# Rework of the last expert quad's tail: down-weight loading, PSUM placement, residual accumulation, and final norm and output order

A Trainium2 kernel in Tile, reviewed for correctness before it was run.

## The reference

~~~python
import jax, jax.numpy as jnp
from jax import lax
import numpy as np
D_MODEL = 1024
BATCH = 1
SEQ = 512
DEPTH = 1
CHUNK = 64
ATT_HEADS = 8
HEAD_DIM = 64
ATT_WIDTH = ATT_HEADS * HEAD_DIM
LRU_WIDTH = D_MODEL - ATT_WIDTH
LRU_BLOCKS = 8
LRU_BLOCK_DIM = LRU_WIDTH // LRU_BLOCKS
CONV_WIDTH = 4
LRU_C = 8.0
Q_BLOCK = 128
N_GROUPS = 4
EXPERTS_PER_GROUP = 8
TOP_K_INNER = 2
D_EXPERT = 256
RMS_EPS = 1e-6
IN_SIZES = (ATT_WIDTH, ATT_WIDTH, ATT_WIDTH, ATT_HEADS, LRU_WIDTH, LRU_WIDTH)
IN_COLS = sum(IN_SIZES)
kernel_name = 'hymba_fox_rglru_hmoe_block'
def rmsnorm(x, g):
    xf = x.astype(jnp.float32)
    inv = lax.rsqrt(jnp.mean(xf * xf, axis=-1, keepdims=True) + RMS_EPS)
    return (xf * inv * g.astype(jnp.float32)).astype(x.dtype)
def forgetting_attention(q, k, v, log_f):
    b, s, h, dh = q.shape
    c = jnp.cumsum(log_f, axis=1).transpose(0, 2, 1)
    n_blk = s // Q_BLOCK
    q_blk = q.reshape(b, n_blk, Q_BLOCK, h, dh).transpose(1, 0, 2, 3, 4)
    c_blk = c.reshape(b, h, n_blk, Q_BLOCK).transpose(2, 0, 1, 3)
    starts = jnp.arange(n_blk, dtype=jnp.int32) * Q_BLOCK
    k_pos = jnp.arange(s, dtype=jnp.int32)
    scale = HEAD_DIM ** -0.5
    def one_block(args):
        qb, cb, start = args
        logits = jnp.einsum('bqhd,bkhd->bhqk', qb, k, preferred_element_type=jnp.float32) * scale
        decay = cb[..., :, None] - c[..., None, :]
        q_pos = start + jnp.arange(Q_BLOCK, dtype=jnp.int32)
        causal = k_pos[None, :] <= q_pos[:, None]
        logits = jnp.where(causal, logits + decay, -1e30)
        p = jax.nn.softmax(logits, axis=-1)
        return jnp.einsum('bhqk,bkhd->bqhd', p.astype(v.dtype), v)
    out = lax.map(one_block, (q_blk, c_blk, starts))
    return out.transpose(1, 0, 2, 3, 4).reshape(b, s, h * dh)
def causal_depthwise_conv(x, w, bias):
    s = x.shape[1]
    xp = jnp.pad(x, ((0, 0), (CONV_WIDTH - 1, 0), (0, 0)))
    out = bias + w[0] * xp[:, 0:s]
    for tap in range(1, CONV_WIDTH):
        out = out + w[tap] * xp[:, tap:tap + s]
    return out
def block_diag_linear(x, w, b):
    xb = x.reshape(x.shape[:-1] + (LRU_BLOCKS, LRU_BLOCK_DIM))
    y = jnp.einsum('bsni,nij->bsnj', xb, w) + b
    return y.reshape(x.shape)
def rg_lru(x, w_a, b_a, w_x, b_x, lam):
    r = jax.nn.sigmoid(block_diag_linear(x, w_a, b_a)).astype(jnp.float32)
    i = jax.nn.sigmoid(block_diag_linear(x, w_x, b_x))
    log_a = -LRU_C * r * jax.nn.softplus(-lam.astype(jnp.float32))
    a = jnp.exp(log_a)
    mult = jnp.sqrt(-jnp.expm1(2.0 * log_a))
    u = mult * (i * x).astype(jnp.float32)
    def combine(left, right):
        a_l, u_l = left
        a_r, u_r = right
        return a_r * a_l, a_r * u_l + u_r
    _, hseq = lax.associative_scan(combine, (a, u), axis=1)
    return hseq.astype(x.dtype)
def hierarchical_moe(t, w_group, b_group, w_inner, b_inner, w_gate, w_up, w_down):
    group_p = jax.nn.softmax((t @ w_group + b_group).astype(jnp.float32), axis=-1)
    g_w, g_idx = lax.top_k(group_p, 1)
    inner_all = jnp.einsum('nd,gde->nge', t, w_inner) + b_inner
    inner_logits = jnp.take_along_axis(inner_all, g_idx[:, :, None], axis=1)[:, 0]
    inner_p = jax.nn.softmax(inner_logits.astype(jnp.float32), axis=-1)
    e_w, e_idx = lax.top_k(inner_p, TOP_K_INNER)
    e_w = e_w / jnp.sum(e_w, axis=-1, keepdims=True)
    expert_w = jnp.sum(jax.nn.one_hot(e_idx, EXPERTS_PER_GROUP, dtype=jnp.float32) * e_w[..., None], axis=1)
    combine = (g_w[:, :, None]
               * jax.nn.one_hot(g_idx[:, 0], N_GROUPS, dtype=jnp.float32)[:, :, None]
               * expert_w[:, None, :]).astype(t.dtype)
    y = jnp.zeros_like(t)
    for g in range(N_GROUPS):
        hg = jax.nn.silu(jnp.einsum('nd,edf->nef', t, w_gate[g])) * jnp.einsum('nd,edf->nef', t, w_up[g])
        y = y + jnp.einsum('nef,efd->nd', hg * combine[:, g, :, None], w_down[g])
    return y
def setup_inputs(seed: int = 0) -> dict:
    key = jax.random.key(seed)
    ks = jax.random.split(key, 24)
    nrm = jax.random.normal
    L, D, G, E, F = DEPTH, D_MODEL, N_GROUPS, EXPERTS_PER_GROUP, D_EXPERT
    a0 = jax.random.uniform(ks[10], (L, LRU_WIDTH), minval=0.9, maxval=0.999)
    sig = a0 ** (1.0 / LRU_C)
    lam = jnp.log(sig) - jnp.log1p(-sig)
    return {
        'x': nrm(ks[0], (BATCH, SEQ, D), jnp.float32),
        'mix_norm': 1.0 + 0.05 * nrm(ks[1], (L, D), jnp.float32),
        'w_in': nrm(ks[2], (L, D, IN_COLS), jnp.float32) * D ** -0.5,
        'b_forget': jnp.linspace(1.0, 6.0, ATT_HEADS, dtype=jnp.float32) + 0.1 * nrm(ks[3], (L, ATT_HEADS), jnp.float32),
        'conv_w': nrm(ks[4], (L, CONV_WIDTH, LRU_WIDTH), jnp.float32) * CONV_WIDTH ** -0.5,
        'conv_b': 0.02 * nrm(ks[5], (L, LRU_WIDTH), jnp.float32),
        'w_a': nrm(ks[6], (L, LRU_BLOCKS, LRU_BLOCK_DIM, LRU_BLOCK_DIM), jnp.float32) * LRU_BLOCK_DIM ** -0.5,
        'b_a': 0.02 * nrm(ks[7], (L, LRU_BLOCKS, LRU_BLOCK_DIM), jnp.float32),
        'w_x': nrm(ks[8], (L, LRU_BLOCKS, LRU_BLOCK_DIM, LRU_BLOCK_DIM), jnp.float32) * LRU_BLOCK_DIM ** -0.5,
        'b_x': 0.02 * nrm(ks[9], (L, LRU_BLOCKS, LRU_BLOCK_DIM), jnp.float32),
        'lru_lambda': lam,
        'w_out': nrm(ks[11], (L, D, D), jnp.float32) * D ** -0.5,
        'ffn_norm': 1.0 + 0.05 * nrm(ks[12], (L, D), jnp.float32),
        'w_group': nrm(ks[13], (L, D, G), jnp.float32) * D ** -0.5,
        'b_group': 0.01 * nrm(ks[14], (L, G), jnp.float32),
        'w_inner': nrm(ks[15], (L, G, D, E), jnp.float32) * D ** -0.5,
        'b_inner': 0.01 * nrm(ks[16], (L, G, E), jnp.float32),
        'w_gate': nrm(ks[17], (L, G, E, D, F), jnp.float32) * D ** -0.5,
        'w_up': nrm(ks[18], (L, G, E, D, F), jnp.float32) * D ** -0.5,
        'w_down': nrm(ks[19], (L, G, E, F, D), jnp.float32) * F ** -0.5,
        'final_norm': 1.0 + 0.05 * nrm(ks[20], (D,), jnp.float32),
    }
def reference(x, mix_norm, w_in, b_forget, conv_w, conv_b, w_a, b_a, w_x, b_x, lru_lambda,
              w_out, ffn_norm, w_group, b_group, w_inner, b_inner, w_gate, w_up, w_down, final_norm):
    b, s, d = x.shape
    split_points = [int(v) for v in np.cumsum(IN_SIZES)[:-1]]
    for l in range(DEPTH):
        h = rmsnorm(x, mix_norm[l])
        z = h @ w_in[l]
        q, k, v, f_logit, gate_in, rec_in = jnp.split(z, split_points, axis=-1)
        log_f = jax.nn.log_sigmoid(f_logit.astype(jnp.float32) + b_forget[l].astype(jnp.float32))
        att = forgetting_attention(q.reshape(b, s, ATT_HEADS, HEAD_DIM),
                                   k.reshape(b, s, ATT_HEADS, HEAD_DIM),
                                   v.reshape(b, s, ATT_HEADS, HEAD_DIM), log_f)
        rec = causal_depthwise_conv(rec_in, conv_w[l], conv_b[l])
        rec = rg_lru(rec, w_a[l], b_a[l], w_x[l], b_x[l], lru_lambda[l])
        lru_out = rec * jax.nn.gelu(gate_in, approximate=True)
        x = x + jnp.concatenate([att, lru_out], axis=-1) @ w_out[l]
        h2 = rmsnorm(x, ffn_norm[l]).reshape(b * s, d)
        y = hierarchical_moe(h2, w_group[l], b_group[l], w_inner[l], b_inner[l],
                             w_gate[l], w_up[l], w_down[l])
        x = x + y.reshape(b, s, d)
    return rmsnorm(x, final_norm)
_drawn_inputs = setup_inputs
def setup_inputs(seed=0):
    import zlib
    import numpy as np
    out = dict(_drawn_inputs(seed))
    spreads = {}
    factors = {'b_a': 29.923, 'b_x': 6.488, 'b_group': 3.851, 'b_inner': 3.699}
    for name, (base, spread) in spreads.items():
        noise = np.random.default_rng([zlib.crc32(name.encode()), seed]).standard_normal(out[name].shape)
        drawn = base * np.exp(spread * noise) if base else spread * noise
        out[name] = __import__('jax').numpy.asarray(drawn.astype(out[name].dtype))
    for name, factor in factors.items():
        out[name] = (out[name] * factor).astype(out[name].dtype)
    return out
~~~

## The kernel before

This version passed the check below.

Parts that the change does not touch are left out, as marked.

~~~python
from contextlib import ExitStack
import concourse.bass as bass
import concourse.tile as tile
from concourse import mybir
from concourse._compat import with_exitstack
from concourse.masks import make_identity
F32 = mybir.dt.float32
F32R = mybir.dt.float32r
BF16 = mybir.dt.bfloat16
F16 = mybir.dt.float16
I32 = mybir.dt.int32
AF = mybir.ActivationFunctionType
ALU = mybir.AluOpType
AX = mybir.AxisListType
PSUM = bass.MemoryType.PSUM
P = 128
D = 1024
T = 512
NT = T // P
KT = D // P
NH = 8
DH = 64
NG = 4
EG = 8
NE = NG * EG
NS = NE - EG
F = 256
CAP = 32
EPS = 1e-6
H2S = 2.0 ** 16
CS = 2.0 ** 15
C1 = 2.0 ** 11
NRING = 12
SLOT = 2080
NRING_M = 4
NRING_B = 2
FLEX = "22222213311010010100010001034021512"
URGENT = "00010000000212103031111211002103020"
PIN_FROM = 28
FIRST = "00 01 02 03 04 05 rank 06 07 gather gather 10 11 sort gather 12 13 weights gather"
LOG1P = [1.0 / (2 * k + 1) for k in range(1, 8)]
@with_exitstack
def block_kernel(ctx, tc, x, mix_norm, w_in, b_forget, conv_w, conv_b, w_a, b_a, w_x, b_x, lru_lambda,
                 w_out, ffn_norm, w_group, b_group, w_inner, b_inner, w_gate, w_up, w_down, final_norm, out):
    nc = tc.nc
    def pool(name, bufs=1, **kw):
        return tc.alloc_tile_pool(name=name, bufs=bufs, reuse_waits="tile", **kw)
# ... lines 48 to 54 left out
    def mm3(out_, lhs, rhs, start, stop):
# ... lines 56 to 58 left out
        mm(out_, al, bh, False, stop)
    def tr(out_, in_, n=P):
        pin(nc.tensor.transpose(out=out_, in_=in_, identity=ident[0:n, 0:n]))
    def tt(out_, a, b, op):
        return pin(nc.vector.tensor_tensor(out=out_, in0=a, in1=b, op=op), 2)
    def ts(out_, a, s1, op0, s2=None, op1=ALU.bypass):
        pin(nc.vector.tensor_scalar(out=out_, in0=a, scalar1=s1, scalar2=s2, op0=op0, op1=op1), 2)
    def stt(out_, a, s, b, op0, op1):
# ... lines 67 to 69 left out
    def act(out_, in_, func, **kw):
        pin(nc.scalar.activation(out=out_, in_=in_, func=func, **kw), 2)
    def split(hi, lo, src, eng=None):
        act(hi, src, AF.Copy)
        if eng is None:
            return tt(lo, src, hi.bitcast(F32), ALU.subtract)
        return eng.tensor_tensor(out=lo, in0=src, in1=hi.bitcast(F32), op=ALU.subtract)
    def load(out_, in_):
        return tc.keep_in_program_order(nc.sync.dma_start(out=out_, in_=in_))
    def newton(y, t, v):
# ... lines 80 to 82 left out
    def rsqrt(ssq, seed_act):
        shape = list(ssq.shape)
        v, y, t = (work.tile(shape, F32, name=f"rs_{i}", tag=f"rs_{i}{shape[1]}", bufs=2) for i in range(3))
# ... lines 86 to 95 left out
    def log1p_half(e, tag):
        shape = list(e.shape)
        s, s2, a = (work.tile(shape, F32, name=f"lp_{i}", tag=f"{tag}{i}") for i in range(3))
# ... lines 99 to 116 left out
    def psum(tag):
        return ps.tile([P, 512], F32, name="ps_" + tag, tag=tag, bufs={"mm": 2, "tr": 2, "lg": 3, "pv": 1}[tag])
    def slot(dt=F32):
        return ring.tile([P, SLOT], dt, name="slot", tag="slot")
# ... lines 121 to 124 left out
    def w4(name, shape=None, dt=F32):
        return work.tile(shape or [P, D], dt, name=name, tag="w4", bufs=2)
    def w2(name, shape=None, dt=F32):
        return work.tile(shape or [P, T], dt, name=name, tag="w2", bufs=6)
    def hold8():
        return hold.tile([P, 2048], F32R, name="hold8", tag="hold8")
    xs = keep.tile([P, NT, D], F32, name="xs")
# ... lines 132 to 141 left out
    def load_wv(half, kk):
# ... lines 143 to 145 left out
        return raw
    def split_wv(raw, eng=None):
        w = pair(1040, k=4, c=260)
        split(w[0], w[1], raw, eng)
# ... lines 150 to 153 left out
    eps = keep.tile([P, 1], F32, name="eps")
# ... lines 155 to 157 left out
    warm = small.tile([P, 1], F32, name="warm", bufs=1)
    act(warm, eps, AF.Sqrt)
    ident = keep.tile([P, P], F32, name="ident")
# ... lines 161 to 167 left out
    def norm_x(t):
        ssq = work.tile([P, 1], F32, name="ssq", bufs=2)
# ... lines 170 to 185 left out
    vv = attn.tile([P, NT, 520], F32, name="vv")
# ... lines 187 to 222 left out
    bf_bc = work.tile([P, NH], F32, name="bf_bc", bufs=1)
# ... lines 224 to 238 left out
    identb = work.tile([P, P], BF16, name="identb")
    nc.gpsimd.tensor_copy(out=identb, in_=ident)
    maskb = work.tile([P, P], BF16, name="maskb")
    nc.gpsimd.memset(maskb, 0.0)
    affine(maskb, ALU.is_ge, -1e30, 0, [[-1, P]], 1)
    sel_f = work.tile([P, NH], F32, name="sel_f", bufs=1)
# ... lines 245 to 247 left out
    sel = keep.tile([P, NH], F32R, name="sel")
    nc.gpsimd.tensor_copy(out=sel, in_=sel_f)
    stri = work.tile([P, P], BF16, name="stri")
    nc.gpsimd.memset(stri, 1.0)
    affine(stri, ALU.is_gt, 0.0, 0, [[1, P]], -1)
    onesb = work.tile([P, P], BF16, name="onesb")
# ... lines 254 to 256 left out
    iota1 = keep.tile([P, CAP], F16, name="iota1")
    nc.gpsimd.tensor_copy(out=iota1, in_=iota_f)
    before = work.tile([P, EG, EG], BF16, name="before")
    nc.gpsimd.memset(before, 1.0)
    affine(before, ALU.is_gt, 0.0, 0, [[1, EG], [-1, EG]], 0)
    wr = work.tile([P, KT, NG + NE], F32, name="wr")
# ... lines 263 to 266 left out
    g8 = work.tile([P, KT], F32, name="g8")
    nc.sync.dma_start(out=g8, in_=ffn_norm[0].rearrange("(p k) -> p k", k=KT))
    g8s = keep.tile([P, KT], F32, name="g8s")
    nc.gpsimd.tensor_scalar(out=g8s, in0=g8, scalar1=1.0 / H2S, scalar2=None, op0=ALU.mult)
    nc.gpsimd.tensor_tensor(out=wr, in0=wr, in1=bc(g8, [P, KT, NG + NE], 2), op=ALU.mult)
    br = work.tile([P, NG + NE], F32, name="br")
# ... lines 273 to 280 left out
    def project(w, store, c, parts=1):
# ... lines 282 to 288 left out
        yield
    def run(gen):
        for _ in gen:
            pass
    xc, tr_, ti_ = (hold8().bitcast(F32).rearrange("p (c t) -> p c t", t=T) for _ in range(3))
    par = work.tile([P, 32], F32, name="par", bufs=1)
# ... lines 295 to 339 left out
    qT = attn.tile([P, 4, T], F32, name="qT")
    kS = attn.tile([P, NH, T], F32R, name="kS")
# ... lines 342 to 351 left out
    bh = work.tile([P, 8], F32, name="bh", bufs=1)
    ts(bh, par[:, 20:28], 0.5, ALU.mult)
    el = work.tile([P, 4], F32, name="el", bufs=1)
# ... lines 355 to 357 left out
    s4 = work.tile([P, 4], F32, name="s4", bufs=1)
    ts(s4, par[:, 28:32], 0.0, ALU.min, 4.0, ALU.mult)
    stt(s4, lp, -8.0, s4, ALU.mult, ALU.add)
    ns4 = work.tile([P, 4], F32, name="ns4", bufs=1)
# ... lines 362 to 371 left out
    cneg = attn.tile([P, T], F32R, name="cneg")
    cT = w2("cT", [NH, T])
    cq = work.tile([P, NT, NH], F32, name="cq", bufs=1)
    lf = work.tile([P, NT, NH], F32, name="lf", bufs=1)
    def forget():
        ef = work.tile([P, NT, NH], F32, name="ef", bufs=1)
# ... lines 378 to 447 left out
    qls = [attn.tile([P, 2, P], F32R, name=f"ql{i}", bufs=1) for i in range(2)]
# ... lines 449 to 451 left out
    def stage_q(qb, hp):
        qh = attn.tile([P, 2, P], F32R, name="qh", bufs=2)
# ... lines 454 to 461 left out
    def logits(qb, hd):
# ... lines 463 to 468 left out
        mm(pl[:, 0:n2], ql[:, hh], kS[:, hd, 0:n2], False, False)
        mm(pl[:, 0:n], sel[:, hd:hd + 1].broadcast_to([P, P]), cneg[:, 0:n], False, False)
        mm(pl[:, qb * P:n], identb, maskb, False, True)
        c1 = cq[:, qb, hd:hd + 1]
        nb = attn.tile([P, 1], F32, name="nb", bufs=4)
        sm = attn.tile([P, 1], F32, name="sm", bufs=4)
        nc.vector.reduce_max(out=nb, in_=pl[:, 0:n], axis=AX.X, negate=True)
        ts(nb, nb, c1, ALU.subtract, c1, ALU.add)
        pe = w2("pe")
# ... lines 478 to 483 left out
    def transpose_p(qb, pe):
        n = (qb + 1) * P
        pt = psum("tr")
        for kt in range(qb + 1):
            tr(pt[:, kt * P:(kt + 1) * P], pe[:, kt * P:(kt + 1) * P])
        pT = w2("pT")
        act(pT[:, 0:n], pt[:, 0:n], AF.Copy)
        return pT
    pvs, oTs = {}, {}
    def weigh(qb, hp, pTs):
        if hp == 0:
            pvs[qb] = psum("pv")
        pv = pvs[qb]
        for kt in range(qb + 1):
            for hh in range(2):
                hd = hp * 2 + hh
                mm(pv[hh * DH:(hh + 1) * DH, hp * P:(hp + 1) * P], vv[:, kt, hd * DH:(hd + 1) * DH],
                   pTs[hh][:, kt * P:(kt + 1) * P], kt == 0, kt == qb)
        if hp == 3:
            oT = work.tile([P, 2, 4, P], F32R, name="oT", bufs=1)
            oTs[qb] = [oT[:, i] for i in range(2)]
            split(oTs[qb][0], oTs[qb][1], pv.rearrange("p (c t) -> p c t", t=P))
    def fill_att(qb):
        for n in range(2):
            yield from out_unit(lambda k: [o[:, k, :] for o in oTs[qb]], wa[n], qb, n)
    lg = work.tile([P, NT, NG + NE], F32, name="lg")
    pos1 = keep.tile([P, NT, NG, EG], F16, name="pos1")
    c16 = keep.tile([P, NT, NG, 3, EG], F16, name="c16")
    over = small.tile([P, 2], F32, name="over", bufs=1)
    cnt = [small.tile([P, NS], F32, name=f"cnt{i}", bufs=1) for i in range(2)]
    h2h, h2l, moe = [], [], []
    def fill_router(t):
        ssq = work.tile([P, 1], F32, name="ssq", bufs=2)
        x_kp = xs[:, t, :].rearrange("t (p k) -> t k p", k=KT)
        h2T = w4("h2T", [P, KT, P])
        act(h2T.rearrange("p k t -> p (k t)"), xs[:, t, :], AF.Square, accum_out=ssq)
        for kk in range(2):
            pt = psum("tr")
            for k in range(4):
                tr(pt[:, k * P:(k + 1) * P], x_kp[:, kk * 4 + k, :])
            if kk:
                act(h2T[:, 4:8, :], pt.rearrange("p (k t) -> p k t", t=P), AF.Copy)
            else:
                nc.vector.tensor_copy(out=h2T[:, 0:4, :], in_=pt.rearrange("p (k t) -> p k t", t=P))
        yield
        inv = rsqrt(ssq, False)
        yield
        pr = psum("tr")
        for k in range(KT):
            mm(pr[:, 0:NG + NE], h2T[:, k, :], wr[:, k, :], k == 0, k == KT - 1)
        stt(lg[:, t, :], pr[:, 0:NG + NE], inv[:, 0:1], br, ALU.mult, ALU.add)
        yield
        invs = (moe[0] if t == 3 else work).tile([P, 1], F32, name="invs", bufs=1 if t == 3 else 2)
# ... lines 537 to 540 left out
        if t == 0:
            c = hold.tile([P, 4 * D], F16, name="h2l", tag="hold8")
            h2l.extend([c[:, i * D:(i + 1) * D] for i in range(4)])
        hi, lo = kd(h2h[t]), kd(h2l[t])
        act(hi, x_kp, AF.Copy, scale=invs[:, 0:1])
        if t == 3:
            yield
# ... lines 548 to 558 left out
    def route(hf):
        tl = slice(2 * hf, 2 * hf + 2)
        s4d = [P, 2, NG, EG]
        lgg = lg[:, tl, 0:NG]
        def two_bytes(shape, dt, name):
            if hf:
                return moe[0].tile(shape, dt, name=name, tag="hgT", bufs=2)
            return work.tile(shape, dt, name=name, tag="msk" if name == "msk" else "si", bufs=1)
        small_ = moe[0].tile([P, 136], F32, name="rt", tag="hg", bufs=1) if hf else work.tile([P, 136], F32, name="rt", bufs=1)
# ... lines 568 to 578 left out
        for t in range(2):
            stt(si[:, t], bc(go[:, t], [P, NG, EG], 2), 0.0,
                lg[:, 2 * hf + t, NG:].rearrange("p (g e) -> p g e", e=EG), ALU.is_equal, ALU.mult)
        pin(nc.vector.reduce_sum(out=il, in_=si.rearrange("p t g e -> p t e g"), axis=AX.X), 2)
        ts(go, go, 0.0, ALU.is_equal)
# ... lines 584 to 591 left out
        yield
        pr = psum("tr")
        mf = msk.rearrange("p t g e -> p t (g e)")
        mm(pr[:, 0:NE], stri, mf[:, 0, :], True, True)
        mm(pr[:, NE:2 * NE], onesb, mf[:, 0, :], True, False)
        mm(pr[:, NE:2 * NE], stri, mf[:, 1, :], False, True)
        pn = pr[:, 2 * NE:2 * NE + NS]
        mm(pn, onesb, mf[:, 0, EG:], True, False)
        mm(pn, onesb, mf[:, 1, EG:], False, True)
        if hf:
            tt(cnt[1], pn, cnt[0], ALU.add)
# ... lines 603 to 632 left out
    def fill(units, n):
        while n and units:
            try:
                next(units[0])
                n -= 1
            except StopIteration:
                units.pop(0)
    def after(qb):
# ... lines 641 to 644 left out
        if qb % 2:
            yield from route(qb // 2)
    items = [(qb, hd) for qb in range(NT) for hd in range(NH)]
    st = {}
    pairs = [(qb, hp) for qb in range(NT) for hp in range(4)]
    stage_q(*pairs[0])
    for i in range(len(items) + 3):
        if i >= PIN_FROM:
            pinned[0] = 1
        if i % 2 == 0 and i // 2 + 1 < len(pairs):
            stage_q(*pairs[i // 2 + 1])
        if i < len(items):
            st[i] = list(logits(*items[i]))
        if 0 <= i - 1 < len(items):
            normalize(items[i - 1][0], *st[i - 1])
        if 0 <= i - 2 < len(items):
            st[i - 2].append(transpose_p(items[i - 2][0], st[i - 2][0]))
        if 0 <= i - 3 < len(items):
            qb, hd = items[i - 3]
            if hd % 2:
                weigh(qb, hd // 2, [st[i - 4][2], st[i - 3][2]])
            if hd == NH - 1 and qb < NT - 1:
                urgent.append(after(qb))
        fill(urgent, int(URGENT[i]))
        fill(flex, int(FLEX[i]))
    fill(flex, 10 ** 6)
    fill(urgent, 10 ** 6)
    attn.release()
    moe.append(pool("moe", bufs=2, side="right"))
    ident16 = moe[0].tile([P, P], F16, name="ident16", bufs=1)
    nc.gpsimd.tensor_copy(out=ident16, in_=ident)
    slotid = []
    bdm = moe[0].tile([P, 3, 4], F32, name="bdm", bufs=1)
# ... lines 678 to 681 left out
    sc3 = moe[0].tile([P, 3], F32, name="sc3", bufs=1)
    for i in range(3):
        nc.gpsimd.memset(sc3[:, i:i + 1], 0.5 / CS / C1 ** i)
    slotid.append(moe[0].tile([P, NS // 4], F32, name="slotid", bufs=1))
    nc.gpsimd.iota(slotid[0], pattern=[[4, NS // 4]], base=1, channel_multiplier=0, allow_small_or_imprecise_dtypes=True)
    for e in range(1, 4):
        nc.gpsimd.tensor_scalar(out=slotid[0][e * CAP:(e + 1) * CAP], in0=slotid[0][e * CAP:(e + 1) * CAP],
                                scalar1=float(e), scalar2=None, op0=ALU.add)
    ring_b = []
    def pst(tag):
        return psum({"gu": "mm", "gz": "lg", "y": "tr", "tr": "pv"}[tag])
    n_chunk = [0]
    first_load = []
    def chunk():
        i = n_chunk[0] % (NRING + NRING_M + NRING_B)
        n_chunk[0] += 1
        if i >= NRING + NRING_M:
            return ring_b[0].tile([P, 2048], F32, name="slot_b", tag="slot_b", bufs=NRING_B)
        if 8 <= i < 8 + NRING_M:
            return moe[0].tile([P, 2048], F32, name="slot_m", tag="slot_m", bufs=NRING_M)
        return slot()[:, 0:2048]
    LIGHT = 3
    quads = [(g, q) for g in range(NG) for q in range(2)]
    def first_rank(g):
        return 0 if g == LIGHT else g * EG
    wg_v, wu_v = (w[0].rearrange("g e (p k) f -> (g e) p k f", k=KT) for w in (w_gate, w_up))
    wd_v = w_down[0].rearrange("g e r d -> (g e) r d")
    ids = []
    def experts(g, q):
        if g == 0:
            return [slice(q * 4 + e, q * 4 + e + 1) for e in range(4)]
        r0 = first_rank(g) + q * 4
        lds, vals = nc.values_load_multi_w_load_instructions(
            ids[0][0:1, r0:r0 + 4], engines=[mybir.EngineType.SP], min_val=EG, max_val=NE - 1,
            skip_runtime_bounds_check_because="the ranks of the experts are a permutation, whatever the tokens")
        for ld in lds:
            tc.keep_in_program_order(ld)
        return [bass.ds(v, 1) for v in vals]
    def load_gate_up(ex, kc=2):
        gu = [[None] * 4 for _ in range(KT)]
        ec = 4 // kc
        for k in range(0, KT, kc):
            for e in range(0, 4, ec):
                w = chunk().rearrange("p (e u k f) -> p e u k f", e=ec, u=2, k=kc)
                for e2 in range(ec):
                    for u, src in ((0, wg_v), (1, wu_v)):
                        ld = load(w[:, e2, u], src[ex[e + e2]].rearrange("o p k f -> (o p) k f")[:, k:k + kc])
                        if not first_load:
                            first_load.append(ld)
                            tc.add_manual_dep(ld.ins, last_split[-1].ins.name,
                                              mybir.DependencyInfo(mybir.DependencyClass.NoSync,
                                                                   mybir.DependencyReason.SCHED_ONLY),
                                              reason="the slots go to the output weights first")
                for k2 in range(kc):
                    for e2 in range(ec):
                        gu[k + k2][e + e2] = w[:, e2, :, k2]
        return gu
    def load_down(ex, halves=False):
        dn = [[[], []] for _ in range(2)]
        if halves:
            for n in range(2):
                for j in range(2):
                    w = chunk().rearrange("p (e d) -> p e d", e=4)
                    for e in range(4):
                        load(w[:, e], wd_v[ex[e]].rearrange("o r d -> (o r) d")[j * P:(j + 1) * P, n * 512:(n + 1) * 512])
                        dn[n][j].append(w[:, e])
            return dn
        for j in range(2):
            for e in range(0, 4, 2):
                w = chunk().rearrange("p (e d) -> p e d", e=2)
                for e2 in range(2):
                    load(w[:, e2], wd_v[ex[e + e2]].rearrange("o r d -> (o r) d")[j * P:(j + 1) * P])
                    for n in range(2):
                        dn[n][j].append(w[:, e2, n * 512:(n + 1) * 512])
        return dn
    posp, rank1 = [], []
    def sort_parts():
        def y_tile(i, shape, dt):
            return ring_b[0].tile(shape, dt, name=f"srt{i}", tag=f"y{i}", bufs=2)
        io = iota1[:, 0:NS]
        sq2 = [P, NS, NS]
        key = y_tile(0, [P, NS], F32)
        cmp_ = y_tile(1, sq2, F16)
        stt(key, cnt[1], float(CAP), io, ALU.mult, ALU.add)
        tt(cmp_, bc(key, sq2, 1), bc(key, sq2, 2), ALU.is_le)
        rank1.append(moe[0].tile([P, NS], F32, name="rank1", bufs=1))
        pin(nc.vector.reduce_sum(out=rank1[0], in_=cmp_, axis=AX.X), 2)
        yield
        oh = y_tile(1, sq2, F16)
        tt(oh, bc(rank1[0], sq2, 1), bc(io, sq2, 2), ALU.is_equal)
        ex = y_tile(0, sq2, F16)
        tt(ex[0:1], oh[0:1], bc(io[0:1], [1, NS, NS], 1), ALU.mult)
        ids.append(moe[0].tile([1, NS], I32, name="ids", bufs=1))
        idf = moe[0].tile([1, NS], F32, name="idf", tag="cj", bufs=1)
        pin(nc.vector.reduce_sum(out=idf, in_=ex[0:1], axis=AX.X), 2)
        ts(ids[0], idf, float(EG - 1), ALU.add)
        yield
# ... lines 779 to 787 left out
        posp.append(moe[0].tile([P, NT, NS], F16, name="posp", bufs=1))
        yield
    def sort_places(g):
        r0 = first_rank(g)
        t_ = ring_b[0].tile([P, 5, EG, NS], F16, name="sp", tag="y0", bufs=2)
        sh = [P, NT, EG, NS]
        p1 = pos1.rearrange("p t g e -> p t (g e)")[:, :, EG:]
        tt(t_[:, 0], bc(rank1[0], [P, EG, NS], 1), bc(iota1[:, r0:r0 + EG], [P, EG, NS], 2), ALU.is_equal)
# ... lines 796 to 800 left out
    def gather(g, hf):
        parts = gather_parts(g, hf)
        got = next(parts), next(parts)
        run(parts)
        return got
    def gather_parts(g, hf, by_act=False):
        hfs = (0, 1) if g == LIGHT else (hf,)
        s16, s_ = {}, {}
        for h in hfs:
            s_[h] = moe[0].tile([P, 2, EG, CAP], F32R, name=f"s{h}", bufs=1)
            s16[h] = moe[0].tile([P, 2, EG, CAP], F16, name=f"s16{h}", bufs=1)
            for t in range(2):
                tt(s16[h][:, t], bc(iota1, [P, EG, CAP], 1), bc(place_of(g, 2 * h + t), [P, EG, CAP], 2), ALU.is_equal)
            for t in range(2):
                act(s_[h][:, t], s16[h][:, t], AF.Copy)
        yield s16
        xt = (ring_b if hf else moe)[0].tile([P, KT, EG, CAP], F32, name=f"xg{hf}", bufs=1)
        yield xt
        for kk in range(4):
# ... lines 820 to 827 left out
            if kk % 2 or by_act:
                for k in range(2):
                    act(dst[:, k], src[:, k], AF.Copy, scale=g8s[:, kk * 2 + k:kk * 2 + k + 1])
            else:
                tt(dst, src, bc(g8s[:, kk * 2:kk * 2 + 2], [P, 2, 256], 2), ALU.mult)
# ... lines 833 to 838 left out
    def places(g, q, hfs, s16):
        n = NS * 3 if g else 12
        pt = pst("gz")
        pc = pst("tr")[:, 0:n] if len(hfs) > 1 else pt[:, 2 * P:2 * P + n]
        sq = [(2 * h + t, s16[h][:, t, q * 4:q * 4 + 4, :].rearrange("p e c -> p (e c)")) for h in hfs for t in range(2)]
        rows = [slice(e * CAP, (e + 1) * CAP) for e in range(4)]
        for i, (t, v) in enumerate(sq):
            for r in rows:
                mm(pt[r, i * P:(i + 1) * P], v[:, r], ident16, True, True)
        for i, (t, v) in enumerate(sq):
            c = c16[:, t, 1:].rearrange("p g i e -> p (g i e)") if g else c16[:, t, 0, :, q * 4:q * 4 + 4]
            for r in rows:
                mm(pc[r], v[:, r], c, i == 0, i == len(sq) - 1)
        sT = {}
        for i, h in enumerate(hfs):
            sT[h] = ring_b[0].tile([P, 2, P], F32R, name=f"sT{h}", bufs=1)
            act(sT[h], pt[:, 2 * i * P:2 * (i + 1) * P].rearrange("p (t s) -> p t s", t=2), AF.Copy)
        cw = moe[0].tile([P, 1], F32, name=f"cw{hfs[0]}")
        if g:
            sh = [P, NG - 1, 3, EG]
            cj = moe[0].tile(sh, F32, name="cj", bufs=1)
            r0 = first_rank(g) + q * 4
            for i in range(3):
                stt(cj[:, :, i], rank1[0].rearrange("p (g e) -> p g e", e=EG), slotid[0][:, r0 // 4:r0 // 4 + 1],
                    pc.rearrange("p (g i e) -> p g i e", i=3, e=EG)[:, :, i], ALU.is_equal, ALU.mult)
            cs = moe[0].tile([P, 3], F32, name="cs", bufs=1)
            nc.vector.reduce_sum(out=cs, in_=cj.rearrange("p g i e -> p i g e"), axis=AX.XY)
            tt(cs, cs, sc3, ALU.mult)
            nc.vector.reduce_sum(out=cw, in_=cs, axis=AX.X)
        else:
            cj = moe[0].tile([P, 3, 4], F32, name="cj", bufs=1)
            tt(cj, pc.rearrange("p (i e) -> p i e", i=3), bdm, ALU.mult)
            nc.vector.reduce_sum(out=cw, in_=cj, axis=AX.XY)
        return sT, cw
    def hidden(pg, cw):
        hg = moe[0].tile([P, F], F32, name="hg", bufs=1)
# ... lines 875 to 878 left out
    def hidden_T(hg, pt=None, c0=0):
        pt = pst("tr") if pt is None else pt
        for j in range(2):
            for e in range(4):
                mm(pt[e * CAP:(e + 1) * CAP, c0 + j * P:c0 + (j + 1) * P],
                   hg[:, j * P + e * CAP:j * P + (e + 1) * CAP], ident, True, True)
        hgT = moe[0].tile([P, 2, P], F32, name="hgT")
        tt_copy(hgT, pt[:, c0:c0 + 2 * P].rearrange("p (j s) -> p j s", j=2))
        return hgT
    def down_mm(py, hgT, dn, n, js=(0, 1)):
        for j in js:
            for e in range(4):
                mm(py[e * CAP:(e + 1) * CAP, :], hgT[:, j, e * CAP:(e + 1) * CAP], dn[n][j][e], j == 0, j == 1)
        return py
    def split_y(py):
        y = [ring_b[0].tile([P, 512], F32R, name=f"y{i}", bufs=2) for i in range(2)]
        split(y[0], y[1], py)
        return y
    def down(hgT, dn, n):
        return split_y(down_mm(pst("y"), hgT, dn, n))
    def scatter_to(pz, y, sT, start=True):
        for t in range(2):
            for i in range(2):
                mm(pz[t], sT[:, t, :], y[i], start and i == 0, i == 1)
    def scatter_mm(y, sT):
        pz = [pst("gz") for _ in range(2)]
        scatter_to(pz, y, sT)
        return pz
    def scatter_add(pz, t, n):
        sl = xs[:, t, n * 512:(n + 1) * 512]
        tt(sl, sl, pz, ALU.add)
    def scatter(y, sT, hf, n):
        pz = scatter_mm(y, sT)
        for t in range(2):
            scatter_add(pz[t], 2 * hf + t, n)
    out_v = out[0].rearrange("(t p) d -> p t d", p=P)
    def square_out(t, n, src):
        sl = slice(n * 512, (n + 1) * 512)
        act(yo[t][:, sl], src, AF.Square, accum_out=sso[t // 2][:, n, t % 2:t % 2 + 1])
        if n == 0:
            nc.gpsimd.tensor_tensor(out=yo[t][:, sl], in0=src, in1=gfin[:, sl], op=ALU.mult)
    def write_out(t, n, i1, src):
        sl = slice(n * 512, (n + 1) * 512)
        if n == 0:
            act(yo[t][:, sl], yo[t][:, sl], AF.Copy, scale=i1[:, t % 2:t % 2 + 1])
        else:
            stt(yo[t][:, sl], src, i1[:, t % 2:t % 2 + 1], gfin[:, sl], ALU.mult, ALU.mult)
        nc.sync.dma_start(out=out_v[:, t, sl], in_=yo[t][:, sl])
    fin = []
    def rsqrt_parts(hf):
        v, y, t = (fin[0][:, 4 + 3 * hf + i] for i in range(3))
        tt(t, sso[hf][:, 0], sso[hf][:, 1], ALU.add)
# ... lines 931 to 941 left out
    pinned[0] = 1
    gus, dns = {}, {}
    gus[0] = load_gate_up(experts(0, 0), 2)
    run(fill_att(3))
    g00 = gather_parts(0, 0)
    sx = {(0, 0): (next(g00), next(g00))}
    r3 = fill_router(3)
    pg0 = pst("gu")
    next(g00)
    next(g00)
    next(r3)
    next(g00)
    next(r3)
    next(g00)
    next(r3)
    pinned[0] = 2
    r1 = route(1)
    next(r3)
    for _ in range(3):
        next(r1)
    pg1 = pst("gu")
    def gu0(hf, *ks):
        gate_up((pg0, pg1)[hf], sx[0, hf][1], gus[0], 0, ks)
    g01 = gather_parts(0, 1, True)
    for o in FIRST.split():
        if o == "rank":
            next(r1)
            s01 = next(g01)
            run(r3)
            work.release()
            ring_b.append(pool("ring_b"))
            dns[0] = load_down(experts(0, 0))
            sx[0, 1] = s01, next(g01)
        elif o == "weights":
            run(r1)
        elif o == "sort":
            srt = sort_parts()
            next(srt)
            next(srt)
        elif o == "gather":
            next(g01)
        else:
            gu0(int(o[0]), int(o[1]))
    pinned[0] = 1
    held = []
    for i, (g, q) in enumerate(quads[:-1]):
        light = g == LIGHT
        pgs = [pg0, pg1] if i == 0 else [pst("gu") for _ in range(1 if light else 2)]
        def gu_k(hf, ks):
            gate_up(pgs[hf], sx[g, hf][1], gus[i], q, ks)
        def load_next():
            ex = experts(*quads[i + 1])
            gus[i + 1] = load_gate_up(ex, 4)
            dns[i + 1] = load_down(ex, i + 2 == len(quads))
        if light:
            gu_k(0, [0])
            held.pop()()
            gu_k(0, range(1, 5))
            sT, cw = places(g, q, (0, 1), sx[g, 0][0])
            gu_k(0, range(5, KT))
            hgT = hidden_T(hidden(pgs[0], cw))
            load_next()
            y0 = down(hgT, dns[i], 0)
            y1 = down(hgT, dns[i], 1)
            for hf in range(2):
                scatter(y0, sT[hf], hf, 0)
            def rest(y=y1, sT=sT):
                for hf in range(2):
                    scatter(y, sT[hf], hf, 1)
            held.append(rest)
            continue
        st_ = [sx[g, hf][0] for hf in range(2)]
        if i:
            for k in range(4):
                for hf in range(2):
                    gu_k(hf, [k])
                if k == 0:
                    held.pop()()
            if i == 1:
                run(srt)
                ovf = small.tile([P, 1], F32, name="ovf", bufs=1)
                ones_ = small.tile([P, 1], F32, name="ones_", bufs=1)
                nc.vector.memset(ones_, 1.0)
                tt(ovf, over[:, 0:1], over[:, 1:2], ALU.max)
                ts(ovf, ovf, float(CAP), ALU.is_gt)
                pt = pst("tr")
                mm(pt[0:1, 0:1], ovf, ones_, True, True)
                ovi = small.tile([1, 1], I32, name="ovi", bufs=1)
                nc.vector.tensor_copy(out=ovi, in_=pt[0:1, 0:1])
# ... lines 1031 to 1041 left out
        if q == 1:
            sx[g + 1, 0] = gather(g + 1, 0)
        y00 = down(hgT0, dns[i], 0)
        hgT1 = hidden_T(hg1)
        y01 = down(hgT0, dns[i], 1)
        py10 = down_mm(pst("y"), hgT1, dns[i], 0)
        scatter(y00, sT0[0], 0, 0)
        scatter(y01, sT0[0], 0, 1)
        if q == 1 and g + 1 != LIGHT:
            sx[g + 1, 1] = gather(g + 1, 1)
        y10 = split_y(py10)
        y11 = down(hgT1, dns[i], 1)
        def rest(y10=y10, y11=y11, sT=sT1[1]):
            scatter(y10, sT, 1, 0)
            scatter(y11, sT, 1, 1)
        held.append(rest)
    i, (g, q) = len(quads) - 1, quads[-1]
    h0, h1 = slice(0, 512), slice(512, D)
    pg = pst("gu")
    for k in range(KT):
        gate_up(pg, sx[g, 0][1], gus[i], q, [k])
        if k == 0:
            held.pop()()
        if k == 2:
            sT, cw = places(g, q, (0, 1), sx[g, 0][0])
    gfin = ring_b[0].tile([P, D], F32, name="gfin", tag="xg1", bufs=1)
    nc.sync.dma_start(out=gfin, in_=final_norm.partition_broadcast(P))
    yo = [slot()[:, 0:D] for _ in range(NT)]
    fin.append(moe[0].tile([P, 10, 2], F32, name="fin", tag="rank1", bufs=1))
    sso = [fin[0][:, 2 * hf:2 * hf + 2] for hf in range(2)]
    pinned[0] = 2
    hg = hidden(pg, cw)
    act(warm, eps, AF.Sqrt)
    hgT = hidden_T(hg, psum("tr"))
    py0 = psum("mm")
    down_mm(py0, hgT, dns[i], 0, [0])
    down_mm(py0, hgT, dns[i], 0, [1])
    y0 = split_y(py0)
    py1 = psum("tr")
    down_mm(py1, hgT, dns[i], 1, [0])
    pa, pb = ([psum("lg"), psum(tag)] for tag in ("lg", "mm"))
    scatter_to(pa, y0, sT[0])
    for t in range(2):
        scatter_add(pa[t], t, 0)
    scatter_to(pb, y0, sT[1])
    for t in range(2):
        square_out(t, 0, xs[:, t, h0])
    for t in range(2):
        scatter_add(pb[t], 2 + t, 0)
    down_mm(py1, hgT, dns[i], 1, [1])
    y1 = split_y(py1)
    for t in range(2, 4):
        square_out(t, 0, xs[:, t, h0])
    pc, pd = ([psum("lg"), psum(tag)] for tag in ("mm", "tr"))
    scatter_to(pc, y1, sT[0])
    scatter_to(pd, y1, sT[1])
    n0, n1 = (rsqrt_parts(hf) for hf in range(2))
    for t in range(2):
        scatter_add(pc[t], t, 1)
        square_out(t, 1, xs[:, t, h1])
    for t in range(2):
        scatter_add(pd[t], 2 + t, 1)
    i0 = next(n0)
    run(n0)
    for t in range(2, 4):
        square_out(t, 1, xs[:, t, h1])
    write_out(0, 1, i0, xs[:, 0, h1])
    i1 = next(n1)
    run(n1)
    for t in range(NT):
        if t:
            write_out(t, 1, (i0, i1)[t // 2], xs[:, t, h1])
        write_out(t, 0, (i0, i1)[t // 2], None)
    pinned[0] = 0
    ps.release()
    n_over = nc.values_load(ovi[0:1, 0:1], min_val=0, max_val=P)
    with tc.If(n_over > 0):
        pps = pool("pps", bufs=2, space=PSUM)
        h2T = [slot()[:, 0:4 * T].rearrange("p (k t) -> p k t", t=T) for _ in range(2)]
        for t in range(NT):
            hf_ = slot()[:, 0:D].rearrange("p (k d) -> p k d", d=P)
            tt(hf_, kd(h2h[t]).bitcast(F32), kd(h2l[t]), ALU.add)
            for k in range(KT):
                pt = pps.tile([P, 512], F32, name="pt")
                tr(pt[:, 0:P], hf_[:, k, :])
                ts(h2T[k // 4][:, k % 4, t * P:(t + 1) * P], pt[:, 0:P], g8s[:, k:k + 1], ALU.mult)
        wj_v = w_down[0].rearrange("g e (j p) d -> (g e) p j d", p=P)
        ov_v = slot()[:, 0:NT * NE].rearrange("p (t e) -> p t e", e=NE)
        c_v = [c16[:, :, :, i, :].rearrange("p t g e -> p (t g) e") for i in range(3)]
        ov3 = ov_v.rearrange("p t (g e) -> p (t g) e", e=EG)
        ts(ov3, c_v[2], 1.0 / C1, ALU.mult)
        for i in (1, 0):
            tt(ov3, ov3, c_v[i], ALU.add)
            ts(ov3, ov3, 1.0 / (C1 if i else CS), ALU.mult)
        stt(ov3, pos1.rearrange("p t g e -> p (t g) e"), float(CAP), ov3, ALU.is_gt, ALU.mult)
        w = [slot()[:, 0:2048].rearrange("p (k f) -> p k f", f=F) for _ in range(2)]
        wdn = slot()[:, 0:2048].rearrange("p (j d) -> p j d", d=D)
        hT_ = slot()[:, 0:2 * T].rearrange("p (j t) -> p j t", t=T)
        with tc.For_i(0, NE, 1) as e:
            for dst, src in ((w[0], wg_v), (w[1], wu_v), (wdn, wj_v)):
                nc.sync.dma_start(out=dst, in_=src[bass.ds(e, 1)].rearrange("o p a b -> (o p) a b"))
            for j in range(2):
                pp = [pps.tile([P, 512], F32, name=f"pp{i}", bufs=1) for i in range(2)]
# ... lines 1145 to 1150 left out
            for t in range(NT):
                for n in range(2):
                    py = pps.tile([P, 512], F32, name="pyd")
                    for j in range(2):
                        mm(py, hT_[:, j, t * P:(t + 1) * P], wdn[:, j, n * 512:(n + 1) * 512], j == 0, j == 1)
                    sl = xs[:, t, n * 512:(n + 1) * 512]
                    stt(sl, py, ov_v[:, t, bass.ds(e, 1)], sl, ALU.mult, ALU.add)
        gfin = slot()[:, 0:D]
        nc.sync.dma_start(out=gfin, in_=final_norm.partition_broadcast(P))
        for hf in range(2):
            for t in range(2 * hf, 2 * hf + 2):
                for n in range(2):
                    square_out(t, n, xs[:, t, n * 512:(n + 1) * 512])
            nn = rsqrt_parts(hf)
            ii = next(nn)
            run(nn)
            for t in range(2 * hf, 2 * hf + 2):
                for n in range(2):
                    write_out(t, n, ii, xs[:, t, n * 512:(n + 1) * 512])
        pps.release()
    ring_b[0].release()
    moe[0].release()
    ring.release()
    for p_ in (hold, small, keep):
        p_.release()
_INS = ['x', 'mix_norm', 'w_in', 'b_forget', 'conv_w', 'conv_b', 'w_a', 'b_a', 'w_x', 'b_x', 'lru_lambda', 'w_out',
        'ffn_norm', 'w_group', 'b_group', 'w_inner', 'b_inner', 'w_gate', 'w_up', 'w_down', 'final_norm']
_OUT = ((1, T, D), 'float32')
def kernel(**inputs):
    import numpy as np
    import concourse.bacc as bacc
    from concourse.bass_utils import run_bass_kernel_spmd
    nc = bacc.Bacc("TRN2", target_bir_lowering=False, num_devices=1, dynamic_dma_scratch_size=128)
    arrays, args = {}, {}
    for name in _INS:
        a = np.ascontiguousarray(inputs[name])
        arrays[f"in_{name}_dram"] = a
        args[name] = nc.dram_tensor(f"in_{name}_dram", a.shape, mybir.dt.from_np(a.dtype), kind="ExternalInput").ap()
    shape, dtype = _OUT
    args["out"] = nc.dram_tensor("out_0_dram", shape, mybir.dt.from_np(np.dtype(dtype)), kind="ExternalOutput").ap()
# ... lines 1191 to 1195 left out
~~~

## The change

The tail after the last expert quad should be shorter. The down projections of both output halves now run into two banks at once, so the special half-wise weight load is dropped and all quads load alike. For tokens 256–511 the second half of the residual is first put into PSUM with an identity matmul, and the scatter accumulates onto it, so the final norm reads the sum straight from PSUM. The first two token tiles are normalized and written out while the other two finish, and the PSUM sums are copied back to `xs` for the overflow branch.

~~~diff
--- before.py
+++ after.py
@@ -735,18 +735,10 @@
                 for k2 in range(kc):
                     for e2 in range(ec):
                         gu[k + k2][e + e2] = w[:, e2, :, k2]
         return gu
-    def load_down(ex, halves=False):
+    def load_down(ex):
         dn = [[[], []] for _ in range(2)]
-        if halves:
-            for n in range(2):
-                for j in range(2):
-                    w = chunk().rearrange("p (e d) -> p e d", e=4)
-                    for e in range(4):
-                        load(w[:, e], wd_v[ex[e]].rearrange("o r d -> (o r) d")[j * P:(j + 1) * P, n * 512:(n + 1) * 512])
-                        dn[n][j].append(w[:, e])
-            return dn
         for j in range(2):
             for e in range(0, 4, 2):
                 w = chunk().rearrange("p (e d) -> p e d", e=2)
                 for e2 in range(2):
@@ -991,9 +983,9 @@
             gate_up(pgs[hf], sx[g, hf][1], gus[i], q, ks)
         def load_next():
             ex = experts(*quads[i + 1])
             gus[i + 1] = load_gate_up(ex, 4)
-            dns[i + 1] = load_down(ex, i + 2 == len(quads))
+            dns[i + 1] = load_down(ex)
         if light:
             gu_k(0, [0])
             held.pop()()
             gu_k(0, range(1, 5))
@@ -1072,47 +1064,46 @@
     pinned[0] = 2
     hg = hidden(pg, cw)
     act(warm, eps, AF.Sqrt)
     hgT = hidden_T(hg, psum("tr"))
-    py0 = psum("mm")
-    down_mm(py0, hgT, dns[i], 0, [0])
-    down_mm(py0, hgT, dns[i], 0, [1])
-    y0 = split_y(py0)
-    py1 = psum("tr")
-    down_mm(py1, hgT, dns[i], 1, [0])
-    pa, pb = ([psum("lg"), psum(tag)] for tag in ("lg", "mm"))
-    scatter_to(pa, y0, sT[0])
+    pd = [psum("lg") for _ in range(2)]
     for t in range(2):
-        scatter_add(pa[t], t, 0)
-    scatter_to(pb, y0, sT[1])
-    for t in range(2):
-        square_out(t, 0, xs[:, t, h0])
+        mm(pd[t], ident, xs[:, 2 + t, h1], True, False)
+    py = [psum("mm") for _ in range(2)]
+    for j in range(2):
+        for n in range(2):
+            down_mm(py[n], hgT, dns[i], n, [j])
+    ys = [split_y(p_) for p_ in py]
+    pa, pc, pb = ([psum(a), psum(b)] for a, b in (("lg", "pv"), ("tr", "tr"), ("mm", "mm")))
+    scatter_to(pa, ys[0], sT[0])
+    scatter_to(pc, ys[1], sT[0])
+    scatter_to(pb, ys[0], sT[1])
+    scatter_to(pd, ys[1], sT[1], False)
+    n0, n1 = (rsqrt_parts(hf) for hf in range(2))
+    for n, pz in enumerate((pa, pc)):
+        for t in range(2):
+            scatter_add(pz[t], t, n)
+            square_out(t, n, xs[:, t, n * 512:(n + 1) * 512])
     for t in range(2):
         scatter_add(pb[t], 2 + t, 0)
-    down_mm(py1, hgT, dns[i], 1, [1])
-    y1 = split_y(py1)
-    for t in range(2, 4):
-        square_out(t, 0, xs[:, t, h0])
-    pc, pd = ([psum("lg"), psum(tag)] for tag in ("mm", "tr"))
-    scatter_to(pc, y1, sT[0])
-    scatter_to(pd, y1, sT[1])
-    n0, n1 = (rsqrt_parts(hf) for hf in range(2))
+    i0 = next(n0)
     for t in range(2):
-        scatter_add(pc[t], t, 1)
-        square_out(t, 1, xs[:, t, h1])
+        square_out(2 + t, 0, xs[:, 2 + t, h0])
+    run(n0)
+    write_out(0, 1, i0, xs[:, 0, h1])
     for t in range(2):
-        scatter_add(pd[t], 2 + t, 1)
-    i0 = next(n0)
-    run(n0)
-    for t in range(2, 4):
-        square_out(t, 1, xs[:, t, h1])
-    write_out(0, 1, i0, xs[:, 0, h1])
+        square_out(2 + t, 1, pd[t])
+    for t in range(2):
+        if t:
+            write_out(1, 1, i0, xs[:, 1, h1])
+        write_out(t, 0, i0, None)
     i1 = next(n1)
     run(n1)
-    for t in range(NT):
-        if t:
-            write_out(t, 1, (i0, i1)[t // 2], xs[:, t, h1])
-        write_out(t, 0, (i0, i1)[t // 2], None)
+    for t in range(2):
+        write_out(2 + t, 1, i1, pd[t])
+        write_out(2 + t, 0, i1, None)
+    for t in range(2):
+        act(xs[:, 2 + t, h1], pd[t], AF.Copy)
     pinned[0] = 0
     ps.release()
     n_over = nc.values_load(ovi[0:1, 0:1], min_val=0, max_val=P)
     with tc.If(n_over > 0):
~~~

## The check

The check is the build for the chip, then a run in the instruction-level simulator with its race detector on. The run must end, and the outputs must be finite and agree with the reference within bounds. The ways it can end:

A. it passes
B. a data race: two accesses to the same memory (SBUF, PSUM or DRAM) that nothing orders, a PSUM bank conflict among them
C. a semaphore race: a wait that different increments can meet, or an increment or clear that is not ordered with a wait and can change what the wait sees
D. deadlock or hang: instructions wait on each other for ever, whether the build finds the cycle, the simulator stops, or the run times out
E. NaN or inf turns up in an output or on the way
F. wrong values: finite, but they differ from the reference by more than the check allows
G. a read of memory that was never written or still holds another tile's data, or an access out of bounds
H. the build refuses the kernel: no space, an operand or instruction that the hardware rules do not allow, or a check of the builder such as low-precision accumulation
I. the chip stops the program with an error

## The review, before the run

**PSUM slots.** The tags hold mm 2, tr 2, lg 3 and pv 1, which is all eight banks.
- lg: `pd` takes two and `pa[0]` the third. Earlier lg tiles are the held `rest` scatters, freed by `scatter_add`, and the `pt` of `places`, freed by the `sT` copies. All precede `pd` in code.
- pv: `pa[1]` follows the `pc` of `places`, which is freed once the `cj` operations have read it. `hidden_T(hg, psum("tr"))` keeps pv clear.
- tr: `hidden_T` takes one and `pc` takes two. The second waits only for `tt_copy`, which precedes the down matmuls.
- mm: `pg` and then `py` take slots, so `py[1]` waits for `hidden` to read `pg`. `pb` waits for both `split_y` calls. PE reaches `pb` after `pa` and `pc`, and the splits need nothing later from PE.

No cycle appears under `pinned[0] = 2`. PE runs hidden_T, pd seed, py, pa, pc, pb, pd. DVE and ACT run the splits first, then the adds and squares in that same order.

**Accumulation onto `pd`.** This place deserves the least trust. `mm(pd[t], ident, xs[:, 2 + t, h1], True, False)` opens the group over all 128 partitions and 512 columns. `scatter_to(pd, ys[1], sT[1], False)` makes `start and i == 0` false for both products, so both add and the second closes the group. Each `pd[t]` has its own bank, so no other start flag clears its written-bits (the Trainium skill's PSUM page describes that hazard).

The seed reads the current residual. The last add to `xs[:, 2:4, h1]` is in `held.pop()()` at `k == 0`, earlier in code and tracked as a read after write. `ident` and `xs` are F32, so the identity product carries the residual in the kernel's full-precision matmul mode. Mixed operand dtypes in one group already occur in `logits`, which mixes F32R with BF16.

**Readers of `pd`.** ACT squares it, DVE scales it in `write_out`, and ACT copies it back. The DVE read needs `i1`, which needs the squares. For the copy against the DVE read, Tile orders same-bank pairs. `places` already has ACT and DVE reading one bank and passed. GpSimd never sees `pd`, because `square_out` uses it only when `n == 0`, and those sources are `xs`. `write_out` has one PSUM tensor input; `gfin` and the scalar are in SBUF.

**Down weights.** Both layouts use four 2048-column chunks, so `n_chunk` positions do not move. The general path fills `dn[n][j]` with four experts in order, as `down_mm(py[n], hgT, dns[i], n, [j])` expects. There are 96 chunks in total. The last twelve start at position 84 mod 18 = 12 and use ten ring slots. `yo[0]` and `yo[1]` fit the remaining two, and `yo[2]` and `yo[3]` take slots of finished gate/up chunks. First writes are still in the order `yo[0]` to `yo[3]`.

**y tiles.** Two `split_y` results live at once need two slots of `y0` and two of `y1`; both have `bufs=2`. The older pair is freed by the held `rest`.

**Statistics.** Before `next(n0)`, all four squares of tiles 0 and 1 are issued. Before `next(n1)`, all four of tiles 2 and 3 are. No part of `sso` is read unwritten. Each scale is used only after `run(n0)` or `run(n1)`.

**Coverage.** Adds: `pa` gives tiles 0–1 half 0, `pc` tiles 0–1 half 1, `pb` tiles 2–3 half 0, and `pd` tiles 2–3 half 1. All eight output blocks are written once: (0,1), (0,0), (1,1), (1,0), (2,1), (2,0), (3,1), (3,0). Junk squares in `yo` are overwritten before each store.

**Overflow branch.** It needs the full `xs`. `act(xs[:, 2 + t, h1], pd[t], AF.Copy)` restores it before `ps.release()`, after the identity matmul read it.

**Names.** `i` is still 7 at `dns[i]`, and the unpacking order `pa, pc, pb` matches its tag pairs.

Chances: A 89%, B 3%, C 1%, D 2%, E 1%, F 2%, G 1%, H 1%, I 0%.

Forecast: A

## The result

The version passed the check. It also gave the right result on a Trainium2 chip.

## Which parts matter

Each of these was run through the same check:

- the change without its part at lines 739 to 748 (from `def load_down(ex, halves=False):`) of the kernel before: passed the check
- the change without its part at lines 1076 to 1114 (from `py0 = psum("mm")`) of the kernel before: passed the check

## Why

**The seeded banks.** The riskiest step is the group in `pd`. `mm(pd[t], ident, xs[:, 2 + t, h1], True, False)` opens it over all 128 partitions and 512 columns of one bank per tile. `scatter_to(pd, ys[1], sT[1], False)` then passes `start and i == 0`, which is false for both products. So both add, and `i == 1` closes the group. Omitting that `False` would have set the start flag on the first product and, on a chip, overwritten the residual, giving finite but wrong output for the last 256 tokens: their second half loses the residual, and the norm sum that scales both halves is wrong. That slip is not run.

The seed must also hold every earlier expert's contribution. The last earlier add to `xs[:, 2:4, h1]` comes from the light quad's `rest`, called by `held.pop()()` at `k == 0`. It stands before the seed in code, so the seed is a tracked read after write.

**The two down groups.** `down_mm(py[n], hgT, dns[i], n, [j])` runs with `n` innermost, so the groups of both output halves are open at once. `py` holds two separate tiles, hence two banks. Within a bank each expert writes its own 32 partitions, so a start flag there reaches only its own quadrant.

**Slots, in code order.**
- lg (three): the scatter tiles of `rest` and the `pt` of `places` come first and are drained by adds and copies. `pd` then takes two and `pa[0]` one.
- mm (two): `pg` comes first and is read by `hidden`. `py` follows and is read by `split_y`, and `pb` comes last.
- tr (two): `hidden_T(hg, psum("tr"))` is drained by the copy to `hgT` before `pc` needs both.
- pv (one): `places` takes it through `pst("tr")`. Its readers precede `pa[1]`.

In each tag the earlier holder is released by work that stands before the later first write, so no wait points forward.

**Readers of `pd`.** ACT squares it, DVE scales it in `write_out`, and ACT copies it back. Tile orders accesses to one bank, and `i1` also stands between the squares and the DVE read. GpSimd reads its source only under `n == 0`, and every such call passes `xs`. Passing `pd` with `n` equal to 0 would have given GpSimd a PSUM operand, which it cannot access (not run).

**Norm sums.** `next(n0)` follows all four squares of tiles 0 and 1, and `next(n1)` follows all four of tiles 2 and 3. Neither reads an unwritten part of `sso`.

**Weights.** Both layouts make four 2048-column chunks per quad and return `dn[n][j][e]`, so chunk positions do not shift.

**What the runs decide.** The whole change passed, and so did the new load with the old tail. The other partial run restores the old `load_down`. If the call stays `load_down(ex)`, its `halves` branch is never entered, and that run adds nothing about half-wise loads under the new tail.

**What is not settled.**
- No output shows whether the overflow branch was taken. Only that branch needs `act(xs[:, 2 + t, h1], pd[t], AF.Copy)`, so the values of the copy-back may be untested.
- The body of `mm` is left out. That the identity product preserves the residual well enough rests on the pass, and how exact it is stays unknown.
- No timing is shown, so whether the tail became shorter is open.

## On a chip

The Trainium skill's PSUM page says that written-bits persist from earlier kernels and that two engines on one bank and quadrant at the same time raise an error. The check already looks for PSUM bank conflicts, but nothing shows that it starts from the bits an earlier kernel would leave on a chip. Here the version is also reported to give the right result on a Trainium2 chip, which supports the start flag on the `pd` seed and the ordering of its ACT and DVE readers. Whether that run entered the overflow branch is not shown.

## The review in hindsight

The forecast was right. Two steps decided it: tracing the start flag, "makes `start and i == 0` false for both products", and counting each PSUM tag against its earlier holders. It also rightly named the seeded accumulation as the place of least trust.

One detail is loose. "The older pair is freed by the held `rest`" covers only the light quad's second pair. Its first pair is freed earlier, by `scatter(y0, sT[hf], hf, 0)` inside the loop. Both releases precede the new `split_y` calls, so the conclusion stands.

The review also checked that the copy-back is placed correctly, but did not say that a passing run tests its values only if the overflow branch is taken.

## What to carry to other kernels

When a residual is moved into PSUM as the seed of an accumulation, check that the seed alone carries a start flag in its bank and quadrants while the group is open, that it covers every partition and column added later, and that it comes after the last write to its source. Then count each PSUM tag's slots in code order and check that every earlier holder is drained by work that stands before the new tile's first write. Check too that later users of the old buffer, conditional branches included, get the value back, since a pass covers a branch only if it was taken.
